# Parallel HGRN2 and short-convolution mixer block with convolutional gated FFN

A Trainium2 kernel in Tile, and a series of changes to it. Each change is traced through the code, then its result is given.

The kernel processes 1024 tokens in two halves of 512. Every GEMM reads its activations feature-major; its result is feature-major, or token-major where `mm3_tm` is used. Each GEMM operand is split into an F32R pair `hi` and `lo`, and three TensorE matmuls per product accumulate in PSUM tiles from `ps_mm`. The recurrent mixer works in chunks of 128 tokens: `score_steps` builds decayed scores level by level in `S`, and `chunk_steps` forms outputs and carries the state; these steps wait in `fill` and are run by `tick` between runs of GEMM matmuls. Every RMS norm takes its reciprocal root from `rstd`, an integer seed followed by polynomial passes on small tiles of tag `small`. Slots and semaphore waits come from tracked tile accesses, so reads follow writes across engines and DMAs.

## The reference

~~~python
import jax, jax.numpy as jnp
from jax import lax
import numpy as np
D_MODEL = 1024
BATCH = 1
SEQ = 1024
DEPTH = 1
MIX_WIDTH = D_MODEL
HGRN_WIDTH = MIX_WIDTH // 2
HGRN_HEADS = 4
HGRN_HEAD_DIM = HGRN_WIDTH // HGRN_HEADS
CONV_WIDTH = MIX_WIDTH - HGRN_WIDTH
CONV_GROUPS = 8
CONV_K = 3
FFN_CONV_K = 3
D_FF = 2816
CHUNK = 64
EPS = 1e-6
IN_COLS = 4 * HGRN_WIDTH + 3 * CONV_WIDTH
kernel_name = "hgrn2_shortconv_parallel_hybrid"
def rmsnorm(x, g):
    xf = x.astype(jnp.float32)
    y = xf * lax.rsqrt(jnp.mean(xf * xf, axis=-1, keepdims=True) + EPS)
    return (y * g.astype(jnp.float32)).astype(x.dtype)
def causal_dwconv(x, w):
    k = w.shape[0]
    c = x.shape[-1]
    return lax.conv_general_dilated(
        x, w[:, None, :].astype(x.dtype), window_strides=(1,), padding=[(k - 1, 0)],
        dimension_numbers=("NWC", "WIO", "NWC"), feature_group_count=c)
def to_chunks(t):
    b, t_len, _ = t.shape
    t = t.reshape(b, t_len // CHUNK, CHUNK, HGRN_HEADS, HGRN_HEAD_DIM)
    return t.transpose(1, 0, 3, 2, 4)
def from_chunks(t):
    n, b, h, c, d = t.shape
    return t.transpose(1, 0, 3, 2, 4).reshape(b, n * c, h * d)
def hgrn2_chunkwise(q, k, v, log_f):
    bsz = q.shape[0]
    causal = jnp.tril(jnp.ones((CHUNK, CHUNK), dtype=bool))
    def step(state, inp):
        qc, kc, vc, gc = inp
        b = jnp.cumsum(gc, axis=-2)
        diff = b[..., :, None, :] - b[..., None, :, :]
        decay = jnp.exp(jnp.where(causal[:, :, None], diff, -jnp.inf))
        scores = jnp.einsum('bhtk,bhsk,bhtsk->bhts', qc, kc, decay)
        o = (jnp.einsum('bhts,bhsv->bhtv', scores, vc)
             + jnp.einsum('bhtk,bhkv->bhtv', qc * jnp.exp(b), state))
        b_last = b[..., -1:, :]
        state = (jnp.exp(b_last[..., 0, :])[..., None] * state
                 + jnp.einsum('bhsk,bhsv->bhkv', kc * jnp.exp(b_last - b), vc))
        return state, o
    s0 = jnp.zeros((bsz, HGRN_HEADS, HGRN_HEAD_DIM, HGRN_HEAD_DIM), jnp.float32)
    _, o = lax.scan(step, s0, (to_chunks(q), to_chunks(k), to_chunks(v), to_chunks(log_f)))
    return from_chunks(o)
def hgrn2_mixer(q_pre, f_pre, i_pre, g_pre, lb, norm_g):
    dt = q_pre.dtype
    fp = f_pre.astype(jnp.float32)
    lbf = lb.astype(jnp.float32)
    q = jax.nn.silu(q_pre.astype(jnp.float32)) * (HGRN_HEAD_DIM ** -0.5)
    log_f = jnp.logaddexp(jnp.log(lbf), jnp.log1p(-lbf) + jax.nn.log_sigmoid(fp))
    k = (1.0 - lbf) * jax.nn.sigmoid(-fp)
    v = i_pre.astype(jnp.float32)
    o = hgrn2_chunkwise(q, k, v, log_f)
    bsz, t_len, _ = o.shape
    oh = o.reshape(bsz, t_len, HGRN_HEADS, HGRN_HEAD_DIM)
    oh = oh * lax.rsqrt(jnp.mean(oh * oh, axis=-1, keepdims=True) + EPS)
    o = oh.reshape(bsz, t_len, HGRN_WIDTH) * norm_g.astype(jnp.float32)
    return (o * jax.nn.silu(g_pre.astype(jnp.float32))).astype(dt)
def setup_inputs(seed: int = 0) -> dict:
    key = jax.random.key(seed)
    ks = jax.random.split(key, 14)
    f32 = jnp.float32
    def gain(k, shape):
        return 1.0 + 0.05 * jax.random.normal(k, shape, f32)
    return {
        "x": jax.random.normal(ks[0], (BATCH, SEQ, D_MODEL), f32),
        "lb_param": jax.random.normal(ks[1], (DEPTH, HGRN_WIDTH), f32),
        "w_in": jax.random.normal(ks[2], (DEPTH, D_MODEL, IN_COLS), f32) * D_MODEL ** -0.5,
        "w_out": jax.random.normal(ks[3], (DEPTH, MIX_WIDTH, D_MODEL), f32) * MIX_WIDTH ** -0.5,
        "conv_w": jax.random.normal(ks[4], (DEPTH, CONV_K, CONV_WIDTH), f32) * CONV_K ** -0.5,
        "ffn_w_up": jax.random.normal(ks[5], (DEPTH, D_MODEL, 2 * D_FF), f32) * D_MODEL ** -0.5,
        "ffn_conv_w": jax.random.normal(ks[6], (DEPTH, FFN_CONV_K, 2 * D_FF), f32) * FFN_CONV_K ** -0.5,
        "ffn_w_down": jax.random.normal(ks[7], (DEPTH, D_FF, D_MODEL), f32) * D_FF ** -0.5,
        "hgrn_norm_g": gain(ks[8], (DEPTH, HGRN_WIDTH)),
        "pre_mix_g": gain(ks[9], (DEPTH, D_MODEL)),
        "post_mix_g": gain(ks[10], (DEPTH, D_MODEL)),
        "pre_ffn_g": gain(ks[11], (DEPTH, D_MODEL)),
        "post_ffn_g": gain(ks[12], (DEPTH, D_MODEL)),
    }
def reference(x, lb_param, w_in, w_out, conv_w, ffn_w_up, ffn_conv_w, ffn_w_down,
              hgrn_norm_g, pre_mix_g, post_mix_g, pre_ffn_g, post_ffn_g):
    lb_all = jnp.cumsum(jax.nn.softmax(lb_param.astype(jnp.float32), axis=0), axis=0)
    lb_all = lb_all - lb_all[0:1]
    split_pts = [HGRN_WIDTH * j for j in range(1, 5)] + [4 * HGRN_WIDTH + CONV_WIDTH * j for j in range(1, 3)]
    for l in range(DEPTH):
        h = rmsnorm(x, pre_mix_g[l])
        z = jnp.einsum('btd,dc->btc', h, w_in[l])
        q_p, f_p, i_p, g_p, gate_b, gate_c, conv_h = jnp.split(z, split_pts, axis=-1)
        mix_a = hgrn2_mixer(q_p, f_p, i_p, g_p, lb_all[l], hgrn_norm_g[l])
        mix_b = gate_b * causal_dwconv(gate_c * conv_h, conv_w[l])
        mix = jnp.einsum('btc,cd->btd', jnp.concatenate([mix_a, mix_b], axis=-1), w_out[l])
        x = x + rmsnorm(mix, post_mix_g[l])
        h = rmsnorm(x, pre_ffn_g[l])
        u = causal_dwconv(jnp.einsum('btd,df->btf', h, ffn_w_up[l]), ffn_conv_w[l])
        gate, val = jnp.split(u, 2, axis=-1)
        y = jnp.einsum('btf,fd->btd', jax.nn.silu(gate) * val, ffn_w_down[l])
        x = x + rmsnorm(y, post_ffn_g[l])
    return x
_drawn_inputs = setup_inputs
def setup_inputs(seed=0):
    import zlib
    import numpy as np
    out = dict(_drawn_inputs(seed))
    spreads = {}
    factors = {'hgrn_norm_g': 2.737}
    for name, (base, spread) in spreads.items():
        noise = np.random.default_rng([zlib.crc32(name.encode()), seed]).standard_normal(out[name].shape)
        drawn = base * np.exp(spread * noise) if base else spread * noise
        out[name] = __import__('jax').numpy.asarray(drawn.astype(out[name].dtype))
    for name, factor in factors.items():
        out[name] = (out[name] * factor).astype(out[name].dtype)
    return out
~~~

## The kernel

This version passes the check below.

~~~python
from collections import deque
from contextlib import ExitStack
import numpy as np
import concourse.bass as bass
import concourse.tile as tile
from concourse import mybir
from concourse._compat import with_exitstack
F32 = mybir.dt.float32
F32R = mybir.dt.float32r
I32 = mybir.dt.int32
U8 = mybir.dt.uint8
AF = mybir.ActivationFunctionType
ALU = mybir.AluOpType
P = 128
D = 1024
T = 1024
TH = 512
NH = 2
KD = D // P
H = 4
C = 128
NC_H = TH // C
FF = 2816
NF = FF // P
EPS = 1e-6
LEVELS = (1, 2, 4, 8, 16, 32, 64)
X = 8 * C
WARM = 9
V_LB, V_PRE, V_PREF, V_CONV, V_FCONV = 0, 4, 12, 20, 32
V_N = V_FCONV + 3 * 2 * NF
N_MASK = C + C * len(LEVELS)
@with_exitstack
def decoder_kernel(ctx: ExitStack, tc: tile.TileContext, x, xT, w_sq, w_cv, w_out, w_up, w_dn,
                   vecs, hg, post_g, ident_d, masks_d, out):
    nc = tc.nc
    PSUM = bass.MemoryType.PSUM
    cp = ctx.enter_context(tc.tile_pool(name="const", bufs=1))
    wp = ctx.enter_context(tc.tile_pool(name="w", bufs=3))
    ap = ctx.enter_context(tc.tile_pool(name="act", bufs=1))
    dp = ctx.enter_context(tc.tile_pool(name="scratch", bufs=1, space=bass.MemoryType.DRAM))
    ps_mm = ctx.enter_context(tc.tile_pool(name="ps_mm", bufs=4, space=PSUM))
    ps_ax = ctx.enter_context(tc.tile_pool(name="ps_ax", bufs=4, space=PSUM))
    vec = cp.tile([P, V_N], F32, name="vec")
    ones = cp.tile([P, P], F32, name="ones")
    ident = cp.tile([P, P], F32, name="ident")
    m_diag = cp.tile([P, C], U8, name="m_diag")
    m_lev = cp.tile([P, len(LEVELS), 2, H, 64], U8, name="m_lev")
    conv_halo = cp.tile([P, 4, 2], F32, name="conv_halo")
    up_halo = cp.tile([P, 2 * NF, 2], F32, name="up_halo")
    warm = cp.tile([P, 1], F32, name="warm")
    nc.gpsimd.dma_start(vec[:], vecs)
    nc.vector.memset(ones[:], 1.0)
    nc.scalar.activation(warm[:], ones[:, 0:1], AF.Exp)
    ones_r = cp.tile([P, P], F32R, name="ones_r")
    nc.vector.tensor_copy(ones_r[:], ones[:])
    pw = ps_ax.tile([P, P], F32, tag="ax", name="pw")
    for _ in range(WARM):
        nc.tensor.matmul(pw[:], ones[:], ones[:], start=True, stop=True)
    x1_d = dp.tile([NH, NC_H, P, D], F32, name="x1_d")
    def vcol(i):
        return vec[:, i : i + 1]
    def cv(name, dt=F32, shape=(P, TH)):
        return ap.tile(list(shape), dt, tag="cv", bufs=5, name=name)
    def hslot(name):
        return ap.tile([P, TH], F32R, tag="h", bufs=16, name=name)
    def mslot(name):
        return ap.tile([P, D], F32, tag="m", bufs=4, name=name)
    def xslot(name):
        return ap.tile([P, TH], F32, tag="x", bufs=3, name=name)
    def small(name, n=4):
        return ap.tile([P, n], F32, tag="small", bufs=24, name=name)
    def aux(name, shape=(P, TH)):
        return ps_ax.tile(list(shape), F32, tag="ax", name=name)
    def post_gain(i):
        t = ap.tile([P, D], F32, tag="pg", bufs=1, name=f"pg{i}")
        nc.sync.dma_start(t[:], post_g[i].partition_broadcast(P))
        return t
    def split(src, hi, lo):
        nc.scalar.copy(hi, src)
        nc.vector.tensor_tensor(lo, src, hi.bitcast(F32), ALU.subtract)
    def load_w(src, shape, name, pieces=1, queue=None):
        raw = wp.tile(list(shape), F32, tag="wraw", bufs=2, name=f"r_{name}")
        hi = wp.tile(list(shape), F32R, tag="whi", name=f"h_{name}")
        lo = wp.tile(list(shape), F32R, tag="wlo", name=f"l_{name}")
        n = shape[1] // pieces
        for i in range(pieces):
            s = slice(i * n, (i + 1) * n)
            (queue or nc.sync).dma_start(raw[:, s], src[:, s])
            if queue is not None:
                nc.vector.tensor_copy(hi[:, s], raw[:, s])
                nc.vector.tensor_tensor(lo[:, s], raw[:, s], hi[:, s].bitcast(F32), ALU.subtract)
            else:
                split(raw[:, s], hi[:, s], lo[:, s])
        return hi, lo
    def rstd(ssq, n, name, eng=nc.vector):
        w = ssq.shape[1]
        t = small(f"rt_{name}", 2 * w)
        r = small(f"rs_{name}", w)
        v, u, y = t[:, :w], t[:, w:], r[:]
        cubic = eng is nc.vector
        a2 = 8.0 / 3.0 if cubic else 1.0
        eng.tensor_scalar(v, ssq, a2**4 / n, a2**4 * EPS, ALU.mult, ALU.add)
        eng.tensor_scalar(y.bitcast(I32), v.bitcast(I32), -0.5, float(0x5F3759DF), ALU.mult, ALU.add)
        for i in range(2 if cubic else 3):
            if cubic:
                eng.scalar_tensor_tensor(u, y, a2 ** (-2 * i), y, ALU.mult, ALU.mult)
                eng.tensor_tensor(u, u, v, ALU.mult)
                eng.scalar_tensor_tensor(u, u, -10.0 / 3.0, u, ALU.add, ALU.mult)
                eng.scalar_tensor_tensor(y, u, 5.0, y, ALU.add, ALU.mult)
            else:
                eng.tensor_tensor(u, y, y, ALU.mult)
                eng.tensor_tensor(u, u, v, ALU.mult)
                eng.tensor_scalar(u, u, -0.5, 1.5, ALU.mult, ALU.add)
                eng.tensor_tensor(y, u, y, ALU.mult)
        return r
    fill = deque()
    def tick(n=1):
        for _ in range(n):
            if fill:
                fill.popleft()()
    def mm3_fm(ps, whi, wlo, ahi, alo, first, last):
        nc.tensor.matmul(ps, whi, ahi, start=first, stop=False)
        nc.tensor.matmul(ps, whi, alo, start=False, stop=False)
        nc.tensor.matmul(ps, wlo, ahi, start=False, stop=last)
    def mm3_tm(ps, ahi, alo, whi, wlo, first, last):
        nc.tensor.matmul(ps, ahi, whi, start=first, stop=False)
        nc.tensor.matmul(ps, ahi, wlo, start=False, stop=False)
        nc.tensor.matmul(ps, alo, whi, start=False, stop=last)
    def gemm_tile(src, act, name):
        whi, wlo = load_w(src, (P, KD, P), name)
        ps = ps_mm.tile([P, TH], F32, tag="mm", name=f"p_{name}")
        for k in range(KD):
            mm3_fm(ps[:], whi[:, k, :], wlo[:, k, :], act[k][0], act[k][1], k == 0, k == KD - 1)
        return ps
    def gemm_quad(src, act, name, token_major, groups, order=None, pieces=1, rate=1, hooks=None, queue=None):
        order = order or list(range(len(act)))
        pss = [ps_mm.tile([P, TH], F32, tag="mm", name=f"p_{name}_{j}") for j in range(4)]
        ws, i0 = {}, 0
        for gi, n in enumerate(groups):
            ks = range(i0, i0 + n)
            for i in ks:
                if i // 2 not in ws:
                    ws[i // 2] = load_w(src[order[i] // 2], (P, 2, TH), f"{name}_{i // 2}", pieces,
                                         queue if i == 0 else None)
            for j in range(4):
                for i in ks:
                    whi, wlo = (w[:, i % 2, :] for w in ws[i // 2])
                    js = slice(j * P, (j + 1) * P)
                    ahi, alo = act[order[i]]
                    first, last = i == 0, i == len(act) - 1
                    if token_major:
                        mm3_tm(pss[j][:], ahi[:, js], alo[:, js], whi, wlo, first, last)
                    else:
                        mm3_fm(pss[j][:], whi[:, js], wlo[:, js], ahi, alo, first, last)
                if (i0 + n) % 2 == 0 and j % (4 // rate) == 4 // rate - 1:
                    tick()
            i0 += n
            if hooks and gi in hooks:
                hooks[gi]()
        return pss
    PAIRS = (2, 2, 2, 2)
    scope1 = ExitStack()
    zp = scope1.enter_context(tc.tile_pool(name="z", bufs=1))
    def zt(tag, shape, dt=F32, bufs=1, name=None):
        return zp.tile(list(shape), dt, tag=tag, bufs=bufs, name=name or tag)
    lbt = cp.tile([P, 4, H], F32, name="lbt")
    lbp = vec[:, V_LB : V_LB + H]
    e_, s_, lb, oml = (lbt[:, i, :] for i in range(4))
    nc.vector.tensor_tensor(e_, lbp, lbp, ALU.subtract)
    nc.scalar.activation(e_, e_, AF.Exp)
    nc.vector.reciprocal(s_, e_)
    nc.vector.tensor_tensor(s_, s_, e_, ALU.mult)
    nc.vector.tensor_tensor(lb, s_, s_, ALU.subtract)
    nc.vector.tensor_scalar(oml, lb, -1.0, 1.0, ALU.mult, ALU.add)
    S = zt("S", (P, 2, 8, C))
    nc.gpsimd.memset(S[:], 0.0)
    hgb = zt("hgb", (P, TH))
    sums = []
    def make_h(hf):
        act = []
        for k in range(KD):
            xk = xslot(f"xT{hf}_{k}")
            nc.sync.dma_start(xk[:], xT[hf, :, k, :])
            hi, lo = hslot(f"hi{hf}_{k}"), hslot(f"lo{hf}_{k}")
            g = vcol(V_PRE + k)
            nc.scalar.mul(hi[:], xk[:], g)
            nc.vector.scalar_tensor_tensor(lo[:], xk[:], g, hi[:].bitcast(F32), ALU.mult, ALU.subtract)
            act.append((hi[:], lo[:]))
            if hf == 0:
                yield act
                if k == 0:
                    acc = cv("acc")
                    nc.scalar.square(acc[:], xk[:])
                    sums.append(acc)
                else:
                    sq = cv(f"sq_{k}")
                    nc.scalar.square(sq[:], xk[:])
                    nc.vector.tensor_tensor(sums[0][:], sums[0][:], sq[:], ALU.add)
        yield act
    def stats_by_feature():
        pc = aux("pc", (P, NC_H))
        for c in range(NC_H):
            nc.tensor.matmul(pc[:, c : c + 1], sums[0][:, c * C : (c + 1) * C], ones[:, 0:1], start=True, stop=True)
        return rstd(pc[:], D, "x0")
    def stats(hf):
        ssq = small(f"ssx{hf}")
        for c in range(NC_H):
            xc = mslot(f"xs{hf}_{c}")
            nc.sync.dma_start(xc[:], x[hf, c])
            nc.scalar.activation(xc[:], xc[:], AF.Square, accum_out=ssq[:, c : c + 1])
        return rstd(ssq[:], D, f"x{hf}", nc.gpsimd)
    def by_token(hf, r):
        pb = aux(f"pb{hf}", (P, NC_H, C))
        dg = cv(f"dg{hf}", shape=(P, NC_H, C))
        for c in range(NC_H):
            nc.vector.tensor_scalar(dg[:, c, :], ident[:], r[:, c : c + 1], None, ALU.mult)
            nc.tensor.matmul(pb[:, c, :], ones[:], dg[:, c, :], start=True, stop=True)
        rb = zt("rb", (P, TH), name=f"rb{hf}")
        nc.scalar.copy(rb[:], pb.rearrange("p c t -> p (c t)"))
        return rb
    def by_token_through_dram(hf, r):
        rd = dp.tile([NC_H, C], F32, name=f"rd{hf}")
        nc.sync.dma_start(rd.rearrange("c p -> p c"), r[:])
        rb = zt("rb", (P, TH), name=f"rb{hf}")
        nc.sync.dma_start(rb[:], rd.rearrange("c p -> (c p)").partition_broadcast(P))
        return rb
    def for_values(hf, r):
        rq = small(f"rq{hf}")
        nc.gpsimd.tensor_scalar(rq[:], r[:], float(P) ** -0.5, None, ALU.mult)
        return rq
    def evac_f(hf, pss, rb):
        F = zt("F", (P, 2, 8, C), name=f"F{hf}")
        UW = zt("UW", (P, 4, 8, C), name=f"UW{hf}")
        Fv = F.rearrange("p x (g j) t -> p x g j t", j=H)
        kv = UW.rearrange("p (x s) (g j) t -> p x s g j t", x=2, j=H)[:, :, 0]
        for j, ps in enumerate(pss):
            t = cv(f"tf{hf}_{j}")
            nc.vector.tensor_tensor(t[:], ps[:], rb[:], ALU.mult)
            tv = t.rearrange("p (g x t) -> p x g t", g=2, x=2)
            fj, kj = Fv[:, :, :, j, :], kv[:, :, :, j, :]
            nc.scalar.activation(fj, tv, AF.Sigmoid)
            nc.scalar.activation(kj, tv, AF.Sigmoid, scale=-1.0)
            nc.vector.tensor_scalar(fj, fj, oml[:, j : j + 1], lb[:, j : j + 1], ALU.mult, ALU.add)
            nc.vector.tensor_scalar(kj, kj, oml[:, j : j + 1], None, ALU.mult)
        return F, UW
    def evac_q(hf, pss, rb, UW):
        nc.scalar.activation(warm[:], ones[:, 0:1], AF.Silu)
        qv = UW.rearrange("p (x s) (g j) t -> p x s g j t", x=2, j=H)[:, :, 1]
        for j, ps in enumerate(pss):
            t = cv(f"tq{hf}_{j}")
            nc.vector.tensor_tensor(t[:], ps[:], rb[:], ALU.mult)
            nc.scalar.activation(qv[:, :, :, j, :], t.rearrange("p (g x t) -> p x g t", g=2, x=2), AF.Silu)
    def evac_v(hf, pss, rq):
        v = []
        for c, ps in enumerate(pss):
            t = zt("v", (P, TH), bufs=4, name=f"v{hf}_{c}")
            nc.scalar.mul(t[:], ps[:], rq[:, c : c + 1])
            v.append(t)
        return v
    def evac_g(hf, pss, r):
        gg = []
        for c, ps in enumerate(pss):
            t = zt("gg", (P, TH), bufs=4, name=f"gg{hf}_{c}")
            nc.scalar.activation(t[:], ps[:], AF.Silu, scale=r[:, c : c + 1])
            nc.vector.tensor_tensor(t[:], t[:], hgb[:], ALU.mult)
            gg.append(t)
        return gg
    def score_steps(hf, F, UW):
        kq = {}
        def products(xi, g):
            gs = slice(g * H, (g + 1) * H)
            p = cv(f"kq{hf}_{xi}_{g}", shape=(P, H, C))
            nc.vector.tensor_tensor(p[:], UW[:, 2 * xi, gs, :], UW[:, 2 * xi + 1, gs, :], ALU.mult)
            hi = cv(f"kqh{hf}_{xi}_{g}", F32R, (P, H, C))
            lo = cv(f"kql{hf}_{xi}_{g}", F32R, (P, H, C))
            split(p[:], hi[:], lo[:])
            kq[xi, g] = hi, lo
        def diag(xi, g):
            gs = slice(g * H, (g + 1) * H)
            hi, lo = kq[xi, g]
            ps = aux(f"sd{hf}_{xi}_{g}", (P, H, C))
            nc.tensor.matmul(ps[:], ones_r[:], hi[:], start=True, stop=False)
            nc.tensor.matmul(ps[:], ones_r[:], lo[:], start=False, stop=True)
            nc.vector.copy_predicated(S[:, xi, gs, :], m_diag[:].unsqueeze(1).to_broadcast([P, H, C]), ps[:])
            if xi == 1:
                q = UW.rearrange("p (x s) g t -> p x s g t", x=2)[:, :, 1, gs, :]
                nc.vector.tensor_tensor(q, q, F[:, :, gs, :], ALU.mult)
        def view(t, width, offset, *dims):
            return bass.AP(tensor=t[:].tensor, offset=offset, ap=[[width, P], *[list(d) for d in dims]])
        lhss = {}
        def prepare(li, g):
            h = LEVELS[li]
            lhs = zt("lhs", (P, H, C), bufs=2, name=f"lhs{hf}_{li}_{g}")
            nc.scalar.copy(lhs.rearrange("p i (b two h) -> p (i b) two h", two=2, h=h),
                           view(UW, 4 * X, g * H * C, (2 * h, H * C // (2 * h)), (3 * X + h, 2), (1, h)))
            lhss[li, g] = lhs
        def level(li, g):
            h = LEVELS[li]
            nb = C // (2 * h)
            ps = aux(f"sl{hf}_{li}_{g}")
            lhs = lhss.pop((li, g))
            pv = ps.rearrange("p (x g b h) -> p x g b h", x=2, g=H, h=h)
            o, n = g * H * C, H * nb
            for i in range(H):
                rhs = view(UW, 4 * X, X + o + i * C + h, (X - h, 2), (2 * h, nb), (1, h))
                nc.tensor.matmul(pv[:, :, i], lhs[:, i, :], rhs, start=True, stop=True)
            nc.vector.copy_predicated(
                view(S, 2 * X, o + h, (X - h, 2), (2 * h, n), (1, h)),
                m_lev[:, li].rearrange("p x g (b h) -> p x (g b) h", h=h),
                ps.rearrange("p (x n h) -> p x n h", x=2, h=h))
            u = view(UW, 4 * X, o, (3 * X + h, 2), (2 * h, n), (1, h))
            nc.vector.tensor_tensor(u, u, view(F, 2 * X, o + h, (X - h, 2), (2 * h, n), (0, h)), ALU.mult)
            w = view(UW, 4 * X, X + o + h, (X - h, 2), (2 * h, n), (1, h))
            nc.vector.tensor_tensor(w, w, view(F, 2 * X, o, (X + h, 2), (2 * h, n), (0, h)), ALU.mult)
            left = view(F, 2 * X, o, (X, 2), (2 * h, n))
            nc.vector.tensor_tensor(left, left, view(F, 2 * X, o + h, (X, 2), (2 * h, n)), ALU.mult)
        def chain(*fs):
            def run():
                for f, *args in fs:
                    f(*args)
            return run
        xg = [(xi, g) for g in range(2) for xi in range(2)]
        lg = [(li, g) for li in range(len(LEVELS)) for g in range(2)]
        steps = [chain((products, *xg[0]))]
        for i in range(4):
            steps.append(chain((diag, *xg[i]), *([(products, *xg[i + 1])] if i < 3 else []),
                               *([(prepare, 0, i // 2)] if i % 2 else [])))
        for li, g in lg:
            steps.append(chain((level, li, g), *([(prepare, li + 1, g)] if li + 1 < len(LEVELS) else [])))
        return steps
    st = [None]
    def chunk_steps(hf, F, UW, v, gg, ma):
        ma_hi, ma_lo = ma
        def make(c):
            n = f"{hf}_{c}"
            xi, g = c % 2, c // 2
            first = hf == 0 and c == 0
            last = hf == NH - 1 and c == NC_H - 1
            K, Q = UW[:, 2 * xi], UW[:, 2 * xi + 1]
            hs = [(j, g * H + j, slice(j * C, (j + 1) * C)) for j in range(H)]
            box = {}
            def scores():
                ps = aux(f"so{n}", (P, H, C))
                for j, ph, _ in hs:
                    nc.tensor.transpose(ps[:, j, :], S[:, 1, ph, :], ident[:])
                nc.scalar.copy(S[:, 1, g * H : (g + 1) * H, :], ps[:])
            def output():
                if not last:
                    pk = aux(f"kt{n}")
                    for _, ph, js in hs:
                        nc.tensor.transpose(pk[:, js], K[:, ph, :], ident[:])
                    kt = zt("tmp", (P, TH), bufs=2, name=f"kts{n}")
                    nc.scalar.copy(kt[:], pk[:])
                    box["kt"] = kt
                po = aux(f"o{n}")
                for _, ph, js in hs:
                    if not first:
                        nc.tensor.matmul(po[:, js], Q[:, ph, :], st[0][:, js], start=True, stop=False)
                    nc.tensor.matmul(po[:, js], S[:, xi, ph, :], v[c][:, js], start=first, stop=True)
                ssq = small(f"sso{n}")
                junk = cv(f"junk{n}")
                for j, _, js in hs:
                    nc.scalar.activation(junk[:, js], po[:, js], AF.Square, accum_out=ssq[:, j : j + 1])
                r = rstd(ssq[:], C, f"o{n}")
                mx = zt("tmp", (P, TH), bufs=2, name=f"mx{n}")
                for j, _, js in hs:
                    nc.vector.scalar_tensor_tensor(
                        mx[:, js], po[:, js], r[:, j : j + 1], gg[c][:, js], ALU.mult, ALU.mult)
                box["mx"] = mx
            def state():
                if not last:
                    kt = box["kt"]
                    pst = aux(f"st{n}")
                    for _, _, js in hs:
                        nc.tensor.matmul(pst[:, js], kt[:, js], v[c][:, js], start=True, stop=True)
                    new = zt("state", (P, TH), bufs=2, name=f"state{n}")
                    if first:
                        nc.vector.tensor_copy(new[:], pst[:])
                    else:
                        for _, ph, js in hs:
                            nc.vector.scalar_tensor_tensor(
                                new[:, js], st[0][:, js], F[:, xi, ph, 0:1], pst[:, js], ALU.mult, ALU.add)
                    st[0] = new
            def finish():
                cs = slice(c * C, (c + 1) * C)
                pt = aux(f"mt{n}", (P, H, C))
                for j, _, js in hs:
                    nc.tensor.transpose(pt[:, j, :], box["mx"][:, js], ident[:])
                nc.scalar.copy(ma_hi[:, :, cs], pt[:])
                nc.vector.tensor_tensor(ma_lo[:, :, cs], pt[:], ma_hi[:, :, cs].bitcast(F32), ALU.subtract)
            return ([scores] if xi else []), [output, state, finish]
        parts = [make(c) for c in range(NC_H)]
        return [s for p in parts for s in p[0]] + [s for p in parts for s in p[1]]
    def z_conv(hf, act, rb, rates, at_end):
        res = []
        rates = list(rates)
        for j in range(4):
            n = f"{hf}_{j}"
            psc = gemm_tile(w_cv[3 * j], act, f"gc{n}")
            tick(rates.pop(0))
            gc = cv(f"gc{n}")
            nc.vector.tensor_tensor(gc[:], psc[:], rb[:], ALU.mult)
            nc.vector.tensor_tensor(gc[:], gc[:], rb[:], ALU.mult)
            psh = gemm_tile(w_cv[3 * j + 1], act, f"ch{n}")
            tick(rates.pop(0))
            pr = zt("pr", (P, TH + 2), bufs=1, name=f"pr{n}")
            if hf == 0:
                nc.vector.memset(pr[:, 0:2], 0.0)
            else:
                nc.vector.tensor_copy(pr[:, 0:2], conv_halo[:, j, :])
            nc.vector.tensor_tensor(pr[:, 2:], psh[:], gc[:], ALU.mult)
            if hf == 0:
                nc.vector.tensor_copy(conv_halo[:, j, :], pr[:, TH : TH + 2])
            acc = cv(f"ca{n}")
            wc = [vcol(V_CONV + 3 * j + i) for i in range(3)]
            nc.scalar.mul(acc[:], pr[:, 2:], wc[2])
            nc.vector.scalar_tensor_tensor(acc[:], pr[:, 1 : TH + 1], wc[1], acc[:], ALU.mult, ALU.add)
            nc.vector.scalar_tensor_tensor(acc[:], pr[:, 0:TH], wc[0], acc[:], ALU.mult, ALU.add)
            nc.vector.tensor_tensor(acc[:], acc[:], rb[:], ALU.mult)
            psb = gemm_tile(w_cv[3 * j + 2], act, f"gb{n}")
            if j == 3 and at_end is not None:
                at_end()
            tick(rates.pop(0))
            nc.vector.tensor_tensor(acc[:], psb[:], acc[:], ALU.mult)
            hi = zt("mb", (P, TH), F32R, bufs=8, name=f"mbh{n}")
            lo = zt("mb", (P, TH), F32R, bufs=8, name=f"mbl{n}")
            split(acc[:], hi[:], lo[:])
            res.append((hi[:], lo[:]))
        return res
    def normed(pss, nh, gain, ssq, ms, name, then=None):
        for c in range(NC_H):
            if nh == 0:
                ms.append(mslot(f"m_{name}_{c}"))
            ns = slice(nh * TH, (nh + 1) * TH)
            junk = cv(f"jk_{name}_{nh}_{c}")
            nc.scalar.activation(junk[:], pss[c][:], AF.Square, accum_out=ssq[c][:, nh : nh + 1])
            nc.vector.tensor_tensor(ms[c][:, ns], pss[c][:], gain[:, ns], ALU.mult)
            if then is not None:
                then(c)
    def scale_of(ssq, name, eng=nc.gpsimd):
        with tc.high_priority():
            eng.tensor_tensor(ssq[:, 2:3], ssq[:, 0:1], ssq[:, 1:2], ALU.add)
            return rstd(ssq[:, 2:3], D, name, eng)
    def add_residual(m, r, src, name, slot, dst=None, pieces=1):
        n = TH // pieces
        for nh in range(2):
            xk = slot(f"xr_{name}_{nh}")
            nc.sync.dma_start(xk[:], src[:, nh * TH : (nh + 1) * TH])
            for i in range(pieces):
                ns = slice(nh * TH + i * n, nh * TH + (i + 1) * n)
                nc.vector.scalar_tensor_tensor(m[:, ns], m[:, ns], r[:], xk[:, i * n : (i + 1) * n], ALU.mult, ALU.add)
                if dst is not None:
                    (nc.scalar if i else nc.sync).dma_start(dst[:, ns], m[:, ns])
    def staggered(stages):
        def step(t):
            for s in reversed(range(len(stages))):
                if 0 <= t - s < NC_H:
                    stages[s](t - s)
        return [lambda t=t: step(t) for t in range(NC_H + len(stages) - 1)]
    def out_proj(hf, mix, gain, hooks=None):
        ssq = [small(f"ssm{hf}_{c}") for c in range(NC_H)]
        ms, rs, s1 = [], {}, {}
        def scale(c):
            rs[c] = scale_of(ssq[c], f"m{hf}_{c}")
        def residual(c):
            m = ms[c]
            add_residual(m, rs[c], x[hf, c], f"x1{hf}_{c}", xslot)
            nc.sync.dma_start(x1_d[hf, c], m[:])
            s1[c] = small(f"s1{hf}_{c}")
            for i in range(2):
                junk = cv(f"j1{hf}_{c}_{i}")
                nc.scalar.activation(junk[:], m[:, i * TH : (i + 1) * TH], AF.Square, accum_out=s1[c][:, i : i + 1])
        def scale2(c):
            rs[c] = scale_of(s1[c], f"n{hf}_{c}")
        def normalize(c):
            nc.vector.tensor_scalar(ms[c][:], ms[c][:], rs[c][:], None, ALU.mult)
        for nh in range(2):
            pss = gemm_quad(w_out[nh], mix, f"wo{hf}_{nh}", True, PAIRS, order=[4, 5, 6, 7, 0, 1, 2, 3],
                            hooks=hooks if nh == 0 else None)
            normed(pss, nh, gain, ssq, ms, f"o{hf}")
        fill.extend(staggered([scale, residual, scale2, normalize]))
        return ms
    def make_h2(hf, ms, act):
        for k in range(KD):
            pt = aux(f"ht{hf}_{k}", (P, NC_H, C))
            for c in range(NC_H):
                nc.tensor.transpose(pt[:, c, :], ms[c][:, k * P : (k + 1) * P], ident[:])
            pv = pt.rearrange("p c t -> p (c t)")
            hi, lo = hslot(f"uhi{hf}_{k}"), hslot(f"ulo{hf}_{k}")
            g = vcol(V_PREF + k)
            nc.scalar.mul(hi[:], pv, g)
            nc.vector.scalar_tensor_tensor(lo[:], pv, g, hi[:].bitcast(F32), ALU.mult, ALU.subtract)
            act.append((hi[:], lo[:]))
    hgen = make_h(0)
    act_a = next(hgen)
    class Lazy:
        def __len__(self):
            return KD
        def __getitem__(self, k):
            while len(act_a) <= k:
                next(hgen)
            return act_a[k]
    first = {}
    def scale_a():
        for _ in hgen:
            pass
        nc.sync.dma_start(ident[:], ident_d)
        with tc.high_priority():
            first["r"] = stats_by_feature()
    def scale_a_rows():
        with tc.high_priority():
            first["rows"] = by_token(0, first["r"])
    pss = gemm_quad(w_sq[0], Lazy(), "f0", False, (1, 1, 1, 1, 1, 1, 1, 1), pieces=2, queue=nc.scalar,
                    hooks={6: scale_a, 7: scale_a_rows})
    nc.sync.dma_start(hgb[:], hg.partition_broadcast(P))
    r0 = first["r"]
    rb0 = first["rows"]
    rq0 = for_values(0, r0)
    F0, UW0 = evac_f(0, pss, rb0)
    pss = gemm_quad(w_sq[1], act_a, "q0", False, PAIRS)
    evac_q(0, pss, rb0, UW0)
    for i in range(2):
        mf = xslot(f"mf{i}")
        nc.sync.dma_start(mf[:], masks_d[:, i * TH : (i + 1) * TH])
        mv = mf.rearrange("p (l x n) -> p l x n", x=2, n=64)
        if i == 0:
            nc.gpsimd.tensor_copy(m_diag[:], mf[:, 0:C])
        for l in range(1 - i, 4):
            nc.gpsimd.tensor_copy(m_lev[:, 4 * i + l - 1], mv[:, l].unsqueeze(2).to_broadcast([P, 2, H, 64]))
    def mixers(hf, act, F, UW, rb, rq, r, ma, conv_rates, at_end=None):
        fill.extend(score_steps(hf, F, UW))
        v = evac_v(hf, gemm_quad(w_sq[2], act, f"i{hf}", True, PAIRS, rate=2), rq)
        gg = evac_g(hf, gemm_quad(w_sq[3], act, f"g{hf}", True, PAIRS, rate=2), r)
        fill.extend(chunk_steps(hf, F, UW, v, gg, ma))
        mb = z_conv(hf, act, rb, conv_rates, at_end)
        return [(ma[0][:, j, :], ma[1][:, j, :]) for j in range(H)] + mb
    def ma_tiles(hf):
        return [zt(t, (P, H, TH), F32R, name=f"{t}{hf}") for t in ("mah", "mal")]
    act_b = []
    r1 = stats(1)
    mix_a = mixers(0, act_a, F0, UW0, rb0, rq0, r0, ma_tiles(0), (1, 1, 1, 1, 1, 1, 1, 1, 1, 1, 2, 2),
                   at_end=lambda: act_b.extend(list(make_h(1))[-1]))
    rb1 = by_token_through_dram(1, r1)
    rq1 = for_values(1, r1)
    pss = gemm_quad(w_sq[0], act_b, "f1", False, PAIRS)
    tick(len(fill))
    nc.gpsimd.memset(S[:, 1], 0.0)
    F1, UW1 = evac_f(1, pss, rb1)
    gain = post_gain(0)
    x1a = out_proj(0, mix_a, gain)
    evac_q(1, gemm_quad(w_sq[1], act_b, "q1", False, PAIRS, rate=2), rb1, UW1)
    mix_b = mixers(1, act_b, F1, UW1, rb1, rq1, r1, ma_tiles(1), (1, 1, 1, 1, 1, 1, 1, 1, 2, 2, 2, 2))
    h2a, h2b = [], []
    x1b = out_proj(1, mix_b, gain, hooks={0: lambda: make_h2(0, x1a, h2a), 1: lambda: tick(len(fill))})
    scope1.close()
    fp = ctx.enter_context(tc.tile_pool(name="ffn", bufs=1))
    gain = post_gain(1)
    def ffn_up(hf, act):
        res = []
        for j in range(NF):
            side = []
            for s in range(2):
                i = s * NF + j
                n = f"{hf}_{s}_{j}"
                ps = gemm_tile(w_up[i], act, f"u{n}")
                tick()
                wc = [vcol(V_FCONV + 3 * i + t) for t in range(3)]
                a = cv(f"ua{n}")
                nc.scalar.mul(a[:], ps[:], wc[2])
                nc.vector.scalar_tensor_tensor(a[:, 1:], ps[:, : TH - 1], wc[1], a[:, 1:], ALU.mult, ALU.add)
                nc.vector.scalar_tensor_tensor(a[:, 2:], ps[:, : TH - 2], wc[0], a[:, 2:], ALU.mult, ALU.add)
                if hf == 0:
                    nc.vector.tensor_copy(up_halo[:, i, :], ps[:, TH - 2 :])
                else:
                    hl = up_halo[:, i, :]
                    nc.vector.scalar_tensor_tensor(a[:, 0:1], hl[:, 1:2], wc[1], a[:, 0:1], ALU.mult, ALU.add)
                    nc.vector.scalar_tensor_tensor(a[:, 0:2], hl, wc[0], a[:, 0:2], ALU.mult, ALU.add)
                side.append(a)
            gate, val = side
            nc.scalar.activation(gate[:], gate[:], AF.Silu)
            nc.vector.tensor_tensor(gate[:], gate[:], val[:], ALU.mult)
            hi = fp.tile([P, TH], F32R, tag="g", bufs=2 * NF, name=f"gh{hf}_{j}")
            lo = fp.tile([P, TH], F32R, tag="g", bufs=2 * NF, name=f"gl{hf}_{j}")
            split(gate[:], hi[:], lo[:])
            res.append((hi[:], lo[:]))
        return res
    def ffn_down(hf, g, hooks=None):
        ssq = [small(f"ssy{hf}_{c}") for c in range(NC_H)]
        ms, rs = [], {}
        final = hf == NH - 1
        def xr(name):
            return fp.tile([P, TH], F32, tag="xr", bufs=4, name=name)
        def scale(c):
            rs[c] = scale_of(ssq[c], f"y{hf}_{c}", nc.vector if final and c == NC_H - 1 else nc.gpsimd)
        def residual(c):
            add_residual(ms[c], rs[c], x1_d[hf, c], f"y{hf}_{c}", xr, out[hf, c], 2 if final and c == NC_H - 1 else 1)
        def now(c):
            scale(c)
            residual(c)
        for nh in range(2):
            pss = gemm_quad(w_dn[nh], g, f"wd{hf}_{nh}", True, (2,) * 8 + (6,), hooks=hooks if nh == 0 else None)
            normed(pss, nh, gain, ssq, ms, f"y{hf}", now if final and nh else None)
        if not final:
            fill.extend(staggered([scale, residual]))
    ga = ffn_up(0, h2a)
    ffn_down(0, ga, hooks={0: lambda: make_h2(1, x1b, h2b)})
    gb = ffn_up(1, h2b)
    ffn_down(1, gb)
def _masks():
    m = np.zeros((P, N_MASK), np.float32)
    m[:, :C] = np.eye(C, dtype=np.float32)
    p = np.arange(C)[:, None]
    t = np.arange(C)
    for li, h in enumerate(LEVELS):
        same = p // (2 * h) == t // (2 * h)
        left_p, left_t = (p // h) % 2 == 0, (t // h) % 2 == 0
        o = C + C * li
        m[:, o : o + 64] = (same & left_p)[:, ~left_t]
        m[:, o + 64 : o + C] = (same & ~left_p)[:, left_t]
    return m
def _tiles(w):
    return np.ascontiguousarray(w.reshape(-1, P, w.shape[1] // P, P).transpose(2, 1, 0, 3))
def _quads(w):
    return np.ascontiguousarray(w.reshape(-1, 2, P, w.shape[1] // TH, TH).transpose(3, 0, 2, 1, 4))
def kernel(**inputs):
    import concourse.bacc as _bacc
    from concourse.bass_utils import run_bass_kernel_spmd as _run
    a = {k: np.asarray(v) for k, v in inputs.items()}
    x = np.ascontiguousarray(a["x"][0].reshape(NH, NC_H, C, D))
    xT = np.ascontiguousarray(a["x"][0].reshape(NH, TH, KD, P).transpose(0, 3, 2, 1))
    w_in = _quads(a["w_in"][0])
    w_sq = np.ascontiguousarray(w_in[[1, 0, 2, 3]])
    b_, c_, h_ = (_tiles(a["w_in"][0][:, TH * i : TH * (i + 1)]) for i in (4, 5, 6))
    w_cv = np.ascontiguousarray(np.stack([c_, h_, b_], axis=1).reshape(12, P, KD, P))
    def cols(v, n):
        return v.reshape(n, P).T
    def conv_cols(w, n):
        return w.reshape(3, n, P).transpose(2, 1, 0).reshape(P, 3 * n)
    vecs = np.ascontiguousarray(np.concatenate([
        cols(a["lb_param"][0], 4), cols(a["pre_mix_g"][0], 8), cols(a["pre_ffn_g"][0], 8),
        conv_cols(a["conv_w"][0], 4), conv_cols(a["ffn_conv_w"][0], 2 * NF)], axis=1))
    arrays = {
        "x": x, "xT": xT, "w_sq": w_sq, "w_cv": w_cv, "w_out": _quads(a["w_out"][0]),
        "w_up": _tiles(a["ffn_w_up"][0]), "w_dn": _quads(a["ffn_w_down"][0]), "vecs": vecs,
        "hg": np.ascontiguousarray(a["hgrn_norm_g"][0]),
        "post_g": np.ascontiguousarray(np.stack([a["post_mix_g"][0], a["post_ffn_g"][0]])),
        "ident": np.eye(P, dtype=np.float32), "masks": _masks(),
    }
    nc = _bacc.Bacc("TRN2", target_bir_lowering=False, num_devices=1)
    args = [nc.dram_tensor(n, v.shape, mybir.dt.from_np(v.dtype), kind="ExternalInput").ap()
            for n, v in arrays.items()]
    args.append(nc.dram_tensor("out", (NH, NC_H, C, D), F32, kind="ExternalOutput").ap())
    with tile.TileContext(nc) as tc:
        decoder_kernel(tc, *args)
    r = _run(nc, [arrays], core_ids=[0])
    return r.results[0]["out"].reshape(1, T, D)
~~~

## The check

Each version is built for the chip and then run in the instruction-level simulator with its race detector on. The run must end, and the outputs must be finite and agree with the reference within bounds. A version can fail by a data race (a PSUM bank conflict among them), a semaphore race, a deadlock, NaN or inf, wrong values, a read of memory that it has not written, or a refusal by the build. The simulator fills memory that was never written with NaN and refuses most reads of bytes that still belong to an earlier tile. Tile gives a tile its slot at its first write; tiles of one tag take their slots in the order in which the code first writes them, while other ready work may be reordered; a deadlock over slots is found when the kernel is built.

## Change 1, to the kernel above

~~~diff
--- before.py
+++ after.py
@@ -86,33 +86,22 @@
         for i in range(pieces):
             s = slice(i * n, (i + 1) * n)
             (queue or nc.sync).dma_start(raw[:, s], src[:, s])
-            if queue is not None:
-                nc.vector.tensor_copy(hi[:, s], raw[:, s])
-                nc.vector.tensor_tensor(lo[:, s], raw[:, s], hi[:, s].bitcast(F32), ALU.subtract)
-            else:
-                split(raw[:, s], hi[:, s], lo[:, s])
+            split(raw[:, s], hi[:, s], lo[:, s])
         return hi, lo
     def rstd(ssq, n, name, eng=nc.vector):
         w = ssq.shape[1]
         t = small(f"rt_{name}", 2 * w)
-        r = small(f"rs_{name}", w)
-        v, u, y = t[:, :w], t[:, w:], r[:]
-        cubic = eng is nc.vector
-        a2 = 8.0 / 3.0 if cubic else 1.0
+        y = small(f"rs_{name}", w)
+        v, u = t[:, :w], t[:, w:]
+        a2 = 8.0 / 3.0
         eng.tensor_scalar(v, ssq, a2**4 / n, a2**4 * EPS, ALU.mult, ALU.add)
-        eng.tensor_scalar(y.bitcast(I32), v.bitcast(I32), -0.5, float(0x5F3759DF), ALU.mult, ALU.add)
-        for i in range(2 if cubic else 3):
-            if cubic:
-                eng.scalar_tensor_tensor(u, y, a2 ** (-2 * i), y, ALU.mult, ALU.mult)
-                eng.tensor_tensor(u, u, v, ALU.mult)
-                eng.scalar_tensor_tensor(u, u, -10.0 / 3.0, u, ALU.add, ALU.mult)
-                eng.scalar_tensor_tensor(y, u, 5.0, y, ALU.add, ALU.mult)
-            else:
-                eng.tensor_tensor(u, y, y, ALU.mult)
-                eng.tensor_tensor(u, u, v, ALU.mult)
-                eng.tensor_scalar(u, u, -0.5, 1.5, ALU.mult, ALU.add)
-                eng.tensor_tensor(y, u, y, ALU.mult)
-        return r
+        eng.tensor_scalar(y[:].bitcast(I32), v.bitcast(I32), -0.5, float(0x5F3759DF), ALU.mult, ALU.add)
+        for i in range(2):
+            eng.scalar_tensor_tensor(u, y[:], a2 ** (-2 * i), y[:], ALU.mult, ALU.mult)
+            eng.tensor_tensor(u, u, v, ALU.mult)
+            eng.scalar_tensor_tensor(u, u, -10.0 / 3.0, u, ALU.add, ALU.mult)
+            eng.scalar_tensor_tensor(y[:], u, 5.0, y[:], ALU.add, ALU.mult)
+        return y
     fill = deque()
     def tick(n=1):
         for _ in range(n):
@@ -437,10 +426,10 @@
             nc.vector.tensor_tensor(ms[c][:, ns], pss[c][:], gain[:, ns], ALU.mult)
             if then is not None:
                 then(c)
-    def scale_of(ssq, name, eng=nc.gpsimd):
+    def scale_of(ssq, name):
         with tc.high_priority():
-            eng.tensor_tensor(ssq[:, 2:3], ssq[:, 0:1], ssq[:, 1:2], ALU.add)
-            return rstd(ssq[:, 2:3], D, name, eng)
+            nc.gpsimd.tensor_tensor(ssq[:, 2:3], ssq[:, 0:1], ssq[:, 1:2], ALU.add)
+            return rstd(ssq[:, 2:3], D, name, nc.gpsimd)
     def add_residual(m, r, src, name, slot, dst=None, pieces=1):
         n = TH // pieces
         for nh in range(2):
@@ -591,7 +580,7 @@
         def xr(name):
             return fp.tile([P, TH], F32, tag="xr", bufs=4, name=name)
         def scale(c):
-            rs[c] = scale_of(ssq[c], f"y{hf}_{c}", nc.vector if final and c == NC_H - 1 else nc.gpsimd)
+            rs[c] = scale_of(ssq[c], f"y{hf}_{c}")
         def residual(c):
             add_residual(ms[c], rs[c], x1_d[hf, c], f"y{hf}_{c}", xr, out[hf, c], 2 if final and c == NC_H - 1 else 1)
         def now(c):
~~~

The change makes `load_w` always call `split`, gives `rstd` one two-pass cubic iteration for every engine, and fixes `scale_of` to `nc.gpsimd`. Two things are to be checked: whether every instruction `rstd` now issues with `eng=nc.gpsimd`, `scalar_tensor_tensor` included, is one GpSimd can execute, and whether the `nc.scalar` DMA into `raw` and the `split` copy behind it wait on each other without a cycle.

`stats` ends with `return rstd(ssq[:], D, f"x{hf}", nc.gpsimd)`, and `scale_of` passes `nc.gpsimd` on every call. The test `cubic = eng is nc.vector` is gone, so one body serves every engine: two `eng.tensor_scalar`, then in each of two passes three `eng.scalar_tensor_tensor` and one `eng.tensor_tensor`. `scalar_tensor_tensor` is an instruction of VectorE alone; the removed `else` branch gave GpSimd only `tensor_tensor` and `tensor_scalar`.

The first `rstd` traced, in `stats_by_feature`, takes the default `nc.vector` and is legal. The second is `r1 = stats(1)`. Its two `tensor_scalar` lines are accepted, and at `i = 0` the line `eng.scalar_tensor_tensor(u, y[:], a2 ** (-2 * i), y[:], ALU.mult, ALU.mult)` asks GpSimd for an instruction it does not have. `scale_of` holds the same fault but is reached later, in steps that `out_proj` queues.

In `load_w`, two `nc.scalar` DMAs fill disjoint pieces of a fresh `raw`, and each copy waits only for the DMA issued before it, so no circle exists there. The program is refused while `stats(1)` is traced.

Verdict: the build refuses it.

Result: the version was refused by the build.

~~~text
ValueError: I-541: Engine Pool is invalid for TensorScalarPtr instruction. Must be DVE. A scalar_tensor_tensor runs only on the Vector engine (DVE), and the compiler refuses the program. Use nc.vector.scalar_tensor_tensor
  line 643, in kernel: decoder_kernel(tc, *args)
  line 529, in decoder_kernel: r1 = stats(1)
  line 200, in stats: return rstd(ssq[:], D, f"x{hf}", nc.gpsimd)
  line 100, in rstd: eng.scalar_tensor_tensor(u, y[:], a2 ** (-2 * i), y[:], ALU.mult, ALU.mult)
~~~

## Change 2, to the kernel above

~~~diff
--- before.py
+++ after.py
@@ -92,26 +92,19 @@
             else:
                 split(raw[:, s], hi[:, s], lo[:, s])
         return hi, lo
-    def rstd(ssq, n, name, eng=nc.vector):
+    def rstd(ssq, n, name):
         w = ssq.shape[1]
         t = small(f"rt_{name}", 2 * w)
         r = small(f"rs_{name}", w)
         v, u, y = t[:, :w], t[:, w:], r[:]
-        cubic = eng is nc.vector
-        a2 = 8.0 / 3.0 if cubic else 1.0
-        eng.tensor_scalar(v, ssq, a2**4 / n, a2**4 * EPS, ALU.mult, ALU.add)
-        eng.tensor_scalar(y.bitcast(I32), v.bitcast(I32), -0.5, float(0x5F3759DF), ALU.mult, ALU.add)
-        for i in range(2 if cubic else 3):
-            if cubic:
-                eng.scalar_tensor_tensor(u, y, a2 ** (-2 * i), y, ALU.mult, ALU.mult)
-                eng.tensor_tensor(u, u, v, ALU.mult)
-                eng.scalar_tensor_tensor(u, u, -10.0 / 3.0, u, ALU.add, ALU.mult)
-                eng.scalar_tensor_tensor(y, u, 5.0, y, ALU.add, ALU.mult)
-            else:
-                eng.tensor_tensor(u, y, y, ALU.mult)
-                eng.tensor_tensor(u, u, v, ALU.mult)
-                eng.tensor_scalar(u, u, -0.5, 1.5, ALU.mult, ALU.add)
-                eng.tensor_tensor(y, u, y, ALU.mult)
+        a2 = 8.0 / 3.0
+        nc.vector.tensor_scalar(v, ssq, a2**4 / n, a2**4 * EPS, ALU.mult, ALU.add)
+        nc.vector.tensor_scalar(y.bitcast(I32), v.bitcast(I32), -0.5, float(0x5F3759DF), ALU.mult, ALU.add)
+        for i in range(2):
+            nc.vector.scalar_tensor_tensor(u, y, a2 ** (-2 * i), y, ALU.mult, ALU.mult)
+            nc.vector.tensor_tensor(u, u, v, ALU.mult)
+            nc.vector.scalar_tensor_tensor(u, u, -10.0 / 3.0, u, ALU.add, ALU.mult)
+            nc.vector.scalar_tensor_tensor(y, u, 5.0, y, ALU.add, ALU.mult)
         return r
     fill = deque()
     def tick(n=1):
@@ -208,7 +201,7 @@
             xc = mslot(f"xs{hf}_{c}")
             nc.sync.dma_start(xc[:], x[hf, c])
             nc.scalar.activation(xc[:], xc[:], AF.Square, accum_out=ssq[:, c : c + 1])
-        return rstd(ssq[:], D, f"x{hf}", nc.gpsimd)
+        return rstd(ssq[:], D, f"x{hf}")
     def by_token(hf, r):
         pb = aux(f"pb{hf}", (P, NC_H, C))
         dg = cv(f"dg{hf}", shape=(P, NC_H, C))
@@ -437,10 +430,10 @@
             nc.vector.tensor_tensor(ms[c][:, ns], pss[c][:], gain[:, ns], ALU.mult)
             if then is not None:
                 then(c)
-    def scale_of(ssq, name, eng=nc.gpsimd):
+    def scale_of(ssq, name):
         with tc.high_priority():
-            eng.tensor_tensor(ssq[:, 2:3], ssq[:, 0:1], ssq[:, 1:2], ALU.add)
-            return rstd(ssq[:, 2:3], D, name, eng)
+            nc.vector.tensor_tensor(ssq[:, 2:3], ssq[:, 0:1], ssq[:, 1:2], ALU.add)
+            return rstd(ssq[:, 2:3], D, name)
     def add_residual(m, r, src, name, slot, dst=None, pieces=1):
         n = TH // pieces
         for nh in range(2):
@@ -591,7 +584,7 @@
         def xr(name):
             return fp.tile([P, TH], F32, tag="xr", bufs=4, name=name)
         def scale(c):
-            rs[c] = scale_of(ssq[c], f"y{hf}_{c}", nc.vector if final and c == NC_H - 1 else nc.gpsimd)
+            rs[c] = scale_of(ssq[c], f"y{hf}_{c}")
         def residual(c):
             add_residual(ms[c], rs[c], x1_d[hf, c], f"y{hf}_{c}", xr, out[hf, c], 2 if final and c == NC_H - 1 else 1)
         def now(c):
~~~

The change removes the `eng` parameter from `rstd` and `scale_of`, so that all their arithmetic runs on `nc.vector` with the two-pass cubic iteration. Two things are to be checked: whether the high-priority VectorE instructions of `scale_of` can be placed without a cyclic wait over `small` slots, and whether two cubic passes give every former GpSimd caller a reciprocal root within the bounds.

`small` has `bufs=24`, and each `rstd` call first-writes two of its tiles, `rt_` and then `rs_`, now always on VectorE. In code order at most eight of them are in use during one step; at `scale(0)` of `out_proj(0)` they are `r1`, `rq1`, four `ssm0_` tiles, one `rt_` and one `rs_`. First writes of a tag keep code order, so no later tile holds a slot that an earlier one needs, and every reader that frees a slot belongs to earlier code. With at most 8 of 24 in use, the high-priority VectorE work closes no circle; its inputs are ScalarE `accum_out` columns, also written earlier.

The former GpSimd callers pass `n` = `D`. `v` carries `a2**4`, so the seed approximates the root divided by `a2**2`; each pass multiplies by `a2`, and `a2 ** (-2 * i)` cancels that factor in the second pass. A pass turns a relative error e into 2.5e³. The seed is off by up to about 3.5e-2; fp32 rounding of its integer operands adds only about 1e-5. The error becomes 1.1e-4, then 3e-12, under fp32 rounding, so the bounds hold.

Verdict: it passes the check.

Result: the version passed the check.

## Change 3, on top of change 2

~~~diff
--- before.py
+++ after.py
@@ -92,20 +92,20 @@
             else:
                 split(raw[:, s], hi[:, s], lo[:, s])
         return hi, lo
-    def rstd(ssq, n, name):
+    def rstd(ssq, n, name, eng=nc.vector):
         w = ssq.shape[1]
         t = small(f"rt_{name}", 2 * w)
-        r = small(f"rs_{name}", w)
-        v, u, y = t[:, :w], t[:, w:], r[:]
+        y = small(f"rs_{name}", w)
+        v, u = t[:, :w], t[:, w:]
         a2 = 8.0 / 3.0
-        nc.vector.tensor_scalar(v, ssq, a2**4 / n, a2**4 * EPS, ALU.mult, ALU.add)
-        nc.vector.tensor_scalar(y.bitcast(I32), v.bitcast(I32), -0.5, float(0x5F3759DF), ALU.mult, ALU.add)
+        eng.tensor_scalar(v, ssq, a2**4 / n, a2**4 * EPS, ALU.mult, ALU.add)
+        eng.tensor_scalar(y[:].bitcast(I32), v.bitcast(I32), -0.5, float(0x5F3759DF), ALU.mult, ALU.add)
         for i in range(2):
-            nc.vector.scalar_tensor_tensor(u, y, a2 ** (-2 * i), y, ALU.mult, ALU.mult)
-            nc.vector.tensor_tensor(u, u, v, ALU.mult)
-            nc.vector.scalar_tensor_tensor(u, u, -10.0 / 3.0, u, ALU.add, ALU.mult)
-            nc.vector.scalar_tensor_tensor(y, u, 5.0, y, ALU.add, ALU.mult)
-        return r
+            eng.scalar_tensor_tensor(u, y[:], a2 ** (-2 * i), y[:], ALU.mult, ALU.mult)
+            eng.tensor_tensor(u, u, v, ALU.mult)
+            eng.scalar_tensor_tensor(u, u, -10.0 / 3.0, u, ALU.add, ALU.mult)
+            eng.scalar_tensor_tensor(y[:], u, 5.0, y[:], ALU.add, ALU.mult)
+        return y
     fill = deque()
     def tick(n=1):
         for _ in range(n):
@@ -201,7 +201,7 @@
             xc = mslot(f"xs{hf}_{c}")
             nc.sync.dma_start(xc[:], x[hf, c])
             nc.scalar.activation(xc[:], xc[:], AF.Square, accum_out=ssq[:, c : c + 1])
-        return rstd(ssq[:], D, f"x{hf}")
+        return rstd(ssq[:], D, f"x{hf}", nc.gpsimd)
     def by_token(hf, r):
         pb = aux(f"pb{hf}", (P, NC_H, C))
         dg = cv(f"dg{hf}", shape=(P, NC_H, C))
@@ -432,8 +432,8 @@
                 then(c)
     def scale_of(ssq, name):
         with tc.high_priority():
-            nc.vector.tensor_tensor(ssq[:, 2:3], ssq[:, 0:1], ssq[:, 1:2], ALU.add)
-            return rstd(ssq[:, 2:3], D, name)
+            nc.gpsimd.tensor_tensor(ssq[:, 2:3], ssq[:, 0:1], ssq[:, 1:2], ALU.add)
+            return rstd(ssq[:, 2:3], D, name, nc.gpsimd)
     def add_residual(m, r, src, name, slot, dst=None, pieces=1):
         n = TH // pieces
         for nh in range(2):
~~~

The change restores `eng` in `rstd`, issues its cubic iteration on that engine, returns the tile `y`, and sends `stats` and `scale_of` to `nc.gpsimd`. Two things are to be checked: whether GpSimd can execute each instruction of the cubic loop, `scalar_tensor_tensor` included, and whether the integer seed written through `y[:].bitcast(I32)` is formed on GpSimd with the value the iteration needs.

`rstd` now issues its whole body through `eng`: two `tensor_scalar`, then per pass `scalar_tensor_tensor`, `tensor_tensor`, and two more `scalar_tensor_tensor`. `stats` and `scale_of` hand it `nc.gpsimd`; `stats_by_feature` and `output` keep the default `nc.vector`. `scalar_tensor_tensor` is an instruction of VectorE alone, and no branch in the body selects other operations for GpSimd.

The first call traced is `rstd(pc[:], D, "x0")`, on VectorE. The next is `r1 = stats(1)`, before `mixers(0, ...)`. There `eng.scalar_tensor_tensor(u, y[:], a2 ** (-2 * i), y[:], ALU.mult, ALU.mult)` at `i = 0` is placed on GpSimd, which cannot carry it. `scale_of` would repeat the fault, but its first call comes only after `out_proj(0, ...)` has queued it.

The seed line stands before that one and is sound. The Trainium skill's GPSIMD Engine Reference says ordinary elementwise work computes in fp32; bit patterns near 2^30 then round to steps of 64 or 128 against 2^23 per binade, about 1e-5. The build stops at the loop's first line.

Verdict: the build refuses it.

Result: the version was refused by the build.

~~~text
ValueError: I-541: Engine Pool is invalid for TensorScalarPtr instruction. Must be DVE. A scalar_tensor_tensor runs only on the Vector engine (DVE), and the compiler refuses the program. Use nc.vector.scalar_tensor_tensor
  line 647, in kernel: decoder_kernel(tc, *args)
  line 533, in decoder_kernel: r1 = stats(1)
  line 204, in stats: return rstd(ssq[:], D, f"x{hf}", nc.gpsimd)
  line 104, in rstd: eng.scalar_tensor_tensor(u, y[:], a2 ** (-2 * i), y[:], ALU.mult, ALU.mult)
~~~

## Change 4, on top of change 2

This one passes the check and is taken as given; a later change starts from it.

~~~diff
--- before.py
+++ after.py
@@ -92,20 +92,20 @@
             else:
                 split(raw[:, s], hi[:, s], lo[:, s])
         return hi, lo
-    def rstd(ssq, n, name):
+    def rstd(ssq, n, name, eng=nc.vector):
         w = ssq.shape[1]
         t = small(f"rt_{name}", 2 * w)
-        r = small(f"rs_{name}", w)
-        v, u, y = t[:, :w], t[:, w:], r[:]
+        y = small(f"rs_{name}", w)
+        v, u = t[:, :w], t[:, w:]
         a2 = 8.0 / 3.0
-        nc.vector.tensor_scalar(v, ssq, a2**4 / n, a2**4 * EPS, ALU.mult, ALU.add)
-        nc.vector.tensor_scalar(y.bitcast(I32), v.bitcast(I32), -0.5, float(0x5F3759DF), ALU.mult, ALU.add)
+        eng.tensor_scalar(v, ssq, a2**4 / n, a2**4 * EPS, ALU.mult, ALU.add)
+        eng.tensor_scalar(y[:].bitcast(I32), v.bitcast(I32), -0.5, float(0x5F3759DF), ALU.mult, ALU.add)
         for i in range(2):
-            nc.vector.scalar_tensor_tensor(u, y, a2 ** (-2 * i), y, ALU.mult, ALU.mult)
-            nc.vector.tensor_tensor(u, u, v, ALU.mult)
-            nc.vector.scalar_tensor_tensor(u, u, -10.0 / 3.0, u, ALU.add, ALU.mult)
-            nc.vector.scalar_tensor_tensor(y, u, 5.0, y, ALU.add, ALU.mult)
-        return r
+            eng.scalar_tensor_tensor(u, y[:], a2 ** (-2 * i), y[:], ALU.mult, ALU.mult)
+            eng.tensor_tensor(u, u, v, ALU.mult)
+            eng.scalar_tensor_tensor(u, u, -10.0 / 3.0, u, ALU.add, ALU.mult)
+            eng.scalar_tensor_tensor(y[:], u, 5.0, y[:], ALU.add, ALU.mult)
+        return y
     fill = deque()
     def tick(n=1):
         for _ in range(n):
~~~

## Change 5, on top of change 4

~~~diff
--- before.py
+++ after.py
@@ -86,11 +86,7 @@
         for i in range(pieces):
             s = slice(i * n, (i + 1) * n)
             (queue or nc.sync).dma_start(raw[:, s], src[:, s])
-            if queue is not None:
-                nc.vector.tensor_copy(hi[:, s], raw[:, s])
-                nc.vector.tensor_tensor(lo[:, s], raw[:, s], hi[:, s].bitcast(F32), ALU.subtract)
-            else:
-                split(raw[:, s], hi[:, s], lo[:, s])
+            split(raw[:, s], hi[:, s], lo[:, s])
         return hi, lo
     def rstd(ssq, n, name, eng=nc.vector):
         w = ssq.shape[1]
~~~

The change drops the branch on `queue` in `load_w`, so the first weight pair's `hi` is also made by `split` on ScalarE instead of VectorE. Two things are to be checked: whether the `nc.scalar` DMAs into `raw` and the `nc.scalar.copy` calls reading it can be ordered without a cyclic wait, and whether `hi` rounded to `F32R` by ScalarE plus `lo` still reproduces `raw`.

`queue` is `nc.scalar` only for `i == 0` of `f0`, with `pieces=2` and `shape[1]` = 2, so each piece is one K tile. ScalarE's stream gets a DMA into `raw[:, 0:1]`, a copy from it, a DMA into `raw[:, 1:2]`, a copy from it. This `raw` is the first tile of `wraw`, so neither DMA waits for an earlier tenant. Each copy waits for the DMA into its own piece, issued ahead of it, and the pieces do not overlap. The Trainium skill's DMA: Bandwidth & Descriptors page says the full increment of 16 means that the data has landed, and the DMA engines themselves wait on no semaphore. No copy waits for anything behind it, so no circle forms.

`split` runs `nc.scalar.copy(hi, src)`, then `nc.vector.tensor_tensor(lo, src, hi.bitcast(F32), ALU.subtract)`. The subtraction reads the `hi` that was stored, so whatever ScalarE's rounding removed is the value that `lo` receives, up to the rounding of `lo` itself to `F32R`. VectorE's read of `hi` is a tracked dependence on ScalarE's write. `mm3_fm` multiplies by both `whi` and `wlo`, so the pair still carries `raw`.

Verdict: it passes the check.

Result: the version passed the check.

## Change 6, on top of change 2

~~~diff
--- before.py
+++ after.py
@@ -92,7 +92,7 @@
             else:
                 split(raw[:, s], hi[:, s], lo[:, s])
         return hi, lo
-    def rstd(ssq, n, name):
+    def rstd(ssq, n, name, eng=nc.vector):
         w = ssq.shape[1]
         t = small(f"rt_{name}", 2 * w)
         r = small(f"rs_{name}", w)
@@ -201,7 +201,7 @@
             xc = mslot(f"xs{hf}_{c}")
             nc.sync.dma_start(xc[:], x[hf, c])
             nc.scalar.activation(xc[:], xc[:], AF.Square, accum_out=ssq[:, c : c + 1])
-        return rstd(ssq[:], D, f"x{hf}")
+        return rstd(ssq[:], D, f"x{hf}", nc.gpsimd)
     def by_token(hf, r):
         pb = aux(f"pb{hf}", (P, NC_H, C))
         dg = cv(f"dg{hf}", shape=(P, NC_H, C))
@@ -430,10 +430,10 @@
             nc.vector.tensor_tensor(ms[c][:, ns], pss[c][:], gain[:, ns], ALU.mult)
             if then is not None:
                 then(c)
-    def scale_of(ssq, name):
+    def scale_of(ssq, name, eng=nc.gpsimd):
         with tc.high_priority():
-            nc.vector.tensor_tensor(ssq[:, 2:3], ssq[:, 0:1], ssq[:, 1:2], ALU.add)
-            return rstd(ssq[:, 2:3], D, name)
+            eng.tensor_tensor(ssq[:, 2:3], ssq[:, 0:1], ssq[:, 1:2], ALU.add)
+            return rstd(ssq[:, 2:3], D, name, eng)
     def add_residual(m, r, src, name, slot, dst=None, pieces=1):
         n = TH // pieces
         for nh in range(2):
@@ -584,7 +584,7 @@
         def xr(name):
             return fp.tile([P, TH], F32, tag="xr", bufs=4, name=name)
         def scale(c):
-            rs[c] = scale_of(ssq[c], f"y{hf}_{c}")
+            rs[c] = scale_of(ssq[c], f"y{hf}_{c}", nc.vector if final and c == NC_H - 1 else nc.gpsimd)
         def residual(c):
             add_residual(ms[c], rs[c], x1_d[hf, c], f"y{hf}_{c}", xr, out[hf, c], 2 if final and c == NC_H - 1 else 1)
         def now(c):
~~~

The change adds `eng` parameters to `rstd` and `scale_of`, passes engines from their callers, and moves most `scale_of` additions to `nc.gpsimd`, leaving `rstd`'s body written with `nc.vector`. Two things are to be checked: whether the `nc.vector` reads in `rstd` are ordered after the GpSimd write of `ssq[:, 2:3]`, and whether every instruction reached with `eng=nc.gpsimd` is one GpSimd can execute.

`scale_of` issues `eng.tensor_tensor(ssq[:, 2:3], ssq[:, 0:1], ssq[:, 1:2], ALU.add)`. ScalarE wrote columns 0 and 1 through `accum_out`; `rstd` reads column 2 in `nc.vector.tensor_scalar(v, ssq, a2**4 / n, a2**4 * EPS, ALU.mult, ALU.add)`. All are accesses to one `small` tile, so two tracked dependences, ScalarE to GpSimd and GpSimd to VectorE, each get a semaphore wait. The Trainium skill's GPSIMD Engine Reference says an instruction completes only when reads and writes are done on all eight cores, so VectorE sees all 128 partitions of the sum.

Of the 24 `scale_of` calls, 16 come from `out_proj` and 8 from `ffn_down`; the last chunk of the last half passes `nc.vector`, which leaves 23 on GpSimd. The one instruction they place there is the add, a `tensor_tensor` on SBUF columns, which GpSimd executes and which touches no PSUM. `rstd` receives `eng` but its body names `nc.vector` on both `tensor_scalar` lines and on all four lines of the loop, so every `scalar_tensor_tensor` stays on VectorE. The `nc.gpsimd` passed by `stats` likewise selects nothing.

Verdict: it passes the check.

Result: the version passed the check.
